# Two-layer modulated transformer with gated linear attention, differential attention and Fourier mixing

A Trainium2 kernel in Tile, and a series of changes to it. Each change is traced through the code, then its result is given.

The kernel traces two layers; in each, `mixer`, `wout` and `ffn` run as main generators while `drive` interleaves side lanes, picked by the modelled engine times `tpe`, `tdv` and `tac`. Activations, weights and most constants lie in SBUF regions addressed by offset, and PSUM is one tile `P` of eight banks. In `attention`, step `i` puts the scores of unit `i` into banks 0 to 3 on TensorE, and `soft` takes maxima on VectorE and exponentials with row sums on ScalarE, keeping the statistics in `L.sm`. VectorE combines two probability maps per unit in `weights`; in later steps the map is transposed into banks 4 and 5, copied to `WT` and multiplied with the values. Semaphores are generated from the reads and writes in traced order, and conditions such as `consts_done` and `n_post` order the lanes among themselves.

## The inputs

The reference program's inputs, by name, type and shape:

~~~text
x: float32 [1, 512, 1024]
c: float32 [1, 1024]
ctx: float32 [1, 256, 1024]
c_ctx: float32 [1024]
w_mod: float32 [2, 1024, 6144]
b_mod: float32 [2, 6144]
norm_g: float32 [2, 4, 1024]
w_in: float32 [2, 1024, 3584]
w_out: float32 [2, 1024, 1024]
hg_lb_logits: float32 [2, 2, 512]
hg_onorm: float32 [2, 128]
da_lambda: float32 [2, 4, 32]
da_subln: float32 [2, 64]
w_ffn_in: float32 [2, 1024, 5632]
w_ffn_out: float32 [2, 2816, 1024]
~~~

## The kernel

This version passes the check below. Parts that the changes do not touch are left out, as marked.

~~~python
import math
from contextlib import ExitStack
import numpy as np
import concourse.bass as bass
import concourse.tile as tile
from concourse import mybir
F32 = mybir.dt.float32
F32R = mybir.dt.float32r
U8 = mybir.dt.uint8
AF = mybir.ActivationFunctionType
ALU = mybir.AluOpType
AX = mybir.AxisListType
D = 1024
SEQ = 512
CTX = 256
T = SEQ + CTX
NT = T // 128
NTC = CTX // 128
DEPTH = 2
FF = 2816
NFF = FF // 128
EPS = 1e-6
QSCALE = 32 ** -0.5
GRID_W = 64
NW, NR = 5, 3
# ... lines 26 to 31 left out
K0 = RAW0 + NR * 1024
def lam_init(l):
    return 0.8 - 0.6 * math.exp(-0.3 * l)
class Layout:
    def __init__(self):
# ... lines 37 to 48 left out
        self.snc = self.take(2)
        self.lam = self.take(2)
        self.tot = self.take(24)
        self.st = self.take(16)
        self.st2 = self.take(12)
        self.sto = self.take(24)
        self.sta = self.take(24)
        self.mh = self.take(24)
        self.sm = self.take(32)
        self.u = self.take(768)
        self.km = self.take(512)
        self.end = self.o
    def take(self, n):
        r = self.o
        self.o += n
        return r
class Builder:
    def __init__(self, tc, ctx, ins, out):
        self.tc, self.nc, self.ins, self.out = tc, tc.nc, ins, out
        nc = self.nc
        gp = ctx.enter_context(tc.tile_pool(name="arena", bufs=1))
        pp = ctx.enter_context(tc.tile_pool(name="psum", bufs=1, space=bass.MemoryType.PSUM))
        self.L = Layout()
        self.gp = gp
        cuts = [A0, A0 + 6144, B0, B0 + 6144, C0, W0, RAW0, self.L.end]
        self.reg = [[a, b, None, None] for a, b in zip(cuts, cuts[1:])]
        for i, k in enumerate('rrfffrf'):
            self.mode(i, k)
        self.M = gp.tile([128, 7, 128], U8, name="M")
        self.P = pp.tile([128, 4096], F32, name="P")
        p0 = self.P[:, 0:1]
        self.pt, self.poff, self.pps = p0.tensor, p0.offset, p0.ap[0][0]
        self.sides = []
        self.tpe = self.tdv = self.tac = 0.0
        self.ready = {}
    def mode(self, i, k):
        a, b, _, old = self.reg[i]
        if old != k:
            t = self.gp.tile([128, b - a], F32, tag=f"reg{i}", name=f"reg{i}{k}")
            self.reg[i] = [a, b, t, k]
    def find(self, off):
        for a, b, t, _ in self.reg:
            if a <= off < b:
                return a, b, t
    def S(self, off, n):
        a, b, t = self.find(off)
        assert off + n <= b
        return t[:, off - a:off - a + n]
    def V(self, off, *dims, p0=0, np_=128):
        a, b, t = self.find(off)
        t0 = t[:, off - a:off - a + 1]
        ps = t0.ap[0][0]
        return bass.AP(t0.tensor, t0.offset + p0 * ps, [[ps, np_]] + [list(d) for d in dims])
    def B(self, b, n=512, o=0):
        return self.P[:, b * 512 + o:b * 512 + o + n]
    def PV(self, b, o, *dims):
        return bass.AP(self.pt, self.poff + b * 512 + o, [[self.pps, 128]] + [list(d) for d in dims])
    @staticmethod
    def r(ap):
        return ap.bitcast(F32R)
    @staticmethod
    def cols(ap):
        n = 1
        for d in ap.shape[1:]:
            n *= d
        return n
    def mm(self, out, lhsT, rhs, start=True, stop=True):
        n, m = self.cols(rhs), self.cols(lhsT)
        if rhs.dtype == F32R:
            self.tpe += max(0.423 * n, 55)
        elif m == 32:
            self.tpe += 0.46 * n
        elif m == 64 and n == 64:
            self.tpe += 112
        else:
            self.tpe += 425 if n < 96 else max(215, 1.69 * n)
        return self.nc.tensor.matmul(out, lhsT, rhs, start=start, stop=stop)
    def mm3(self, out, lh, ll, rh, rl, start, stop):
        r = self.r
        self.mm(out, r(lh), r(rh), start, False)
        self.mm(out, r(lh), r(rl), False, False)
        self.mm(out, r(ll), r(rh), False, stop)
    def tr(self, out, in_):
        self.tpe += 215
        self.nc.tensor.transpose(out, in_, self.S(self.L.ident, 128))
    def act(self, out, in_, func=AF.Copy, **kw):
        self.tac = max(self.tac, self.tpe) + 230 + 0.84 * self.cols(in_)
        self.nc.scalar.activation(out=out, in_=in_, func=func, **kw)
    def dve(self, n):
        self.tdv = max(self.tdv, self.tpe) + 100 + 1.04 * n
    def tt(self, out, a, b, op):
        self.dve(self.cols(out))
        self.nc.vector.tensor_tensor(out=out, in0=a, in1=b, op=op)
    def ts(self, out, a, s1, s2=None, op0=ALU.mult, op1=None):
        self.dve(self.cols(out) * 0.6)
        if op1 is None:
            self.nc.vector.tensor_scalar(out=out, in0=a, scalar1=s1, scalar2=None, op0=op0)
        else:
            self.nc.vector.tensor_scalar(out=out, in0=a, scalar1=s1, scalar2=s2, op0=op0, op1=op1)
    def stt(self, out, a, s, b, op0, op1):
        self.dve(self.cols(out))
        self.nc.vector.scalar_tensor_tensor(out=out, in0=a, scalar=s, in1=b, op0=op0, op1=op1)
    def dma(self, out, in_):
        self.nc.sync.dma_start(out=out, in_=in_)
    def rsqrt_mean(self, dst, src, n, w):
        g = self.nc.gpsimd
        g.tensor_scalar(out=dst, in0=src, scalar1=1.0 / n, scalar2=EPS, op0=ALU.mult, op1=ALU.add)
        g.tensor_tensor(out=dst, in0=dst, in1=self.S(self.L.mh, w), op=ALU.pow)
        self.tac += 500
    LAG = 300.0
    def step(self, lane):
        try:
            r = next(lane[0])
            self.ready[id(lane)] = (r or max(self.tdv, self.tac)) + self.LAG
        except StopIteration:
            lane.pop(0)
    def due(self, any_=False):
        best = None
        for lane in self.sides:
            if lane:
                t = self.ready.get(id(lane), 0)
                if (any_ or t <= self.tpe) and (best is None or t < best[0]):
                    best = (t, lane)
        return best
    def step_any(self):
        t, lane = self.due(True)
        self.tpe = max(self.tpe, t)
        self.step(lane)
    def busy(self):
        return any(self.sides)
    def drive(self, main, drain=True):
        for c in main:
# ... lines 181 to 187 left out
            while n < 4:
                b = self.due()
                if b is None:
                    break
                self.step(b[1])
# ... lines 193 to 197 left out
    def build_seq(self):
        I = self.ins
        seq = []
        def w(a):
            seq.append((a, 'w'))
        def raw(a):
            seq.append((a, 'raw'))
        def mod(l, m):
            return [I['wmod'][l, m, p] for p in range(8)]
# ... lines 207 to 233 left out
        for a, k in seq:
            self.seq.append([a, k, ns, None])
            ns += k == 'w'
        self.n_dma = self.n_proc = self.n_w = self.n_r = self.n_freed = 0
        self.extra = None
        self.slots = list(range(NR))
    tail_mods = [(0, 3), (0, 4), (0, 2)]
    def pump(self, upto=-1):
        seq, go = self.seq, True
        while go:
# ... lines 244 to 253 left out
            if (self.n_proc < self.n_dma and seq[self.n_proc][2] < self.n_freed + NW
# ... lines 255 to 259 left out
                self.act(self.r(self.S(w, 1024)), rw)
                self.tt(self.r(self.S(w + 1024, 1024)), rw, self.S(w, 1024), ALU.subtract)
                self.slots.append((it[3] - RAW0) // 1024)
                self.n_proc += 1
                go = True
    def get(self):
        while self.seq[self.n_w][1] != 'w':
            self.n_w += 1
        k = self.n_w
        self.n_w += 1
        if k >= self.n_proc:
            self.pump(k)
        assert k < self.n_proc, "stuck"
        return W0 + (self.seq[k][2] % NW) * 2048
    def done(self, n=1):
        self.n_freed += n
        self.pump()
        self.more(n)
    def raw_ready(self):
        while self.n_r < len(self.seq) and self.seq[self.n_r][1] != 'raw':
            self.n_r += 1
        return self.n_r < self.n_dma and self.tpe > self.seq[self.n_r][4] + 5000
    def left(self):
        return self.n_spread
    def get_raw(self):
        self.raw_ready()
        assert self.n_r < self.n_dma, "stuck"
        self.cur_raw = self.seq[self.n_r]
        self.n_r += 1
        return self.cur_raw[3]
    def done_raw(self):
        self.slots.append((self.cur_raw[3] - RAW0) // 1024)
        self.pump()
    def more(self, n=1):
        while n and self.extra and (self.raw_ready() or not self.left()):
            try:
                next(self.extra)
            except StopIteration:
                self.extra = None
            n -= 1
    def gemv(self, l, m, src, free, b0, b1, wr):
        L = self.L
        co = L.mod + (l * 6 + m) * 16
        for nh in range(2):
# ... lines 304 to 318 left out
            p = self.PV(b1, 0, (128, 4), (1, 2))
            self.tt(v, p, self.V(L.bcol + (l * 6 + m) * 8 + 4 * nh, (1, 4), (0, 2)), ALU.add)
            if m % 3:
                g = self.V(L.gcol + (l * 4 + (0, 0, 1, 0, 2, 3)[m]) * 8 + 4 * nh, (1, 4), (0, 2))
                self.stt(v, v, 1.0 if m % 3 == 1 else 0.0, g, ALU.add, ALU.mult)
    def gate(self, l, m, goff, tmp, b0):
        L = self.L
        for c in range(2 if l == 0 else 1):
            for nh in range(2):
                for q in range(4):
                    kc = 4 * nh + q
                    self.ts(self.S(tmp + 128 * q, 128), self.S(L.ident, 128), self.S(L.mod + (l * 6 + m) * 16 + 2 * kc + c, 1))
                self.mm(self.B(b0), self.S(L.ones, 128), self.S(tmp, 512))
                self.act(self.S(goff + c * 1024 + nh * 512, 512), self.B(b0))
                yield
    def adaln(self, t, l, i, H, xn, fulls, b0, b1, park=False):
        L = self.L
# ... lines 336 to 338 left out
        st, rs = self.S(L.st + t, 1), self.S(L.st + 6 + t, 1)
        self.act(xs, x, AF.Square, accum_out=st)
        self.rsqrt_mean(rs, st, D, 1)
        self.ts(xs, x, rs)
        yield
        bb = (b0, b1)
# ... lines 345 to 349 left out
        for hf in range(2):
            for q in range(4):
# ... lines 352 to 354 left out
                if hf == 0:
                    self.ts(o, p, A, Bc, ALU.mult, ALU.add)
                else:
                    self.act(o, p, AF.Identity, scale=A, bias=Bc)
        for hf in range(2):
            f = self.V(fulls[hf], (128, 4), (1, 128))
            hi = self.V(H + hf * 4 * T + t * 128, (T, 4), (1, 128))
            lo = self.V(H + 8 * T + hf * 4 * T + t * 128, (T, 4), (1, 128))
            self.act(self.r(hi), f)
            self.tt(self.r(lo), f, hi, ALU.subtract)
        yield
    def bank(self):
        self.bk = (self.bk + 1) % self.nbk
        return self.bk0 + self.bk
    def proj_f(self, H, segs, cb):
        w = self.get()
        for o, n in segs:
            b = self.bank()
            for kc in range(8):
                self.mm3(self.B(b, n), self.S(w + kc * 128, 128), self.S(w + 1024 + kc * 128, 128),
                         self.S(H + kc * T + o, n), self.S(H + (8 + kc) * T + o, n), kc == 0, kc == 7)
                if kc % 2:
                    yield
            cb(b, o, n)
        self.done()
    def proj_t(self, H, tiles, npc, n, cb, ok=None):
        ws = [self.get() for _ in range(npc)]
        per = 8 // npc
# ... lines 383 to 394 left out
    def oF(self, h):
        return self.RB + (h % 2) * 1536
    def oq(self, h):
        return self.RB + 9216 + (h % 2) * 768
    def oQP(self, h):
        return self.RB + 3072 + (h % 2) * 1536
    def oKS(self, h):
        return self.RB + 6144 + (h % 2) * 1536
    def osc(self, h, c):
        if h % 2 == 0:
            return self.L.u + 128 * (c - self.c0)
        return X0 + (3072 if self.l == 0 else 1536) + 128 * (c - self.c0)
    def gla_levels(self, h):
        while self.n_post < h - 1:
            yield
        L = self.L
        F, q, QP, KS = self.oF(h), self.oq(h), self.oQP(h), self.oKS(h)
        t0, nl = self.c0 * 128, T - self.c0 * 128
        KM = (X0 + 3840 if self.l == 0 else L.km) - t0
        chunks = list(range(2, NT)) if self.c0 else [0, 1, 2, 3, 4, 5]
        self.ts(self.S(KS, 2 * T), self.S(F, 2 * T), -1.0, 1.0, ALU.mult, ALU.add)
        self.tt(self.S(self.osc(h, self.c0), nl), self.S(KS + t0, nl), self.S(KS + T + t0, nl), ALU.add)
        self.tt(self.S(QP + t0, nl), self.S(q + t0, nl), self.S(F + T + t0, nl), ALU.mult)
        self.tt(self.S(QP + T + t0, nl), self.S(q + t0, nl), self.S(F + t0, nl), ALU.mult)
        def bks(lev):
            return (3 + lev % 2, 5, 256 * (lev % 2))
        def dst(lev, c, o=0, n=128):
            a, b, co = bks(lev)
            return self.B(a, n, (c - 2) * 128 + o) if c >= 2 else self.B(b, n, co + c * 128 + o)
        def groups(lev):
            a, b, co = bks(lev)
            return ([(0, 2, b, co)] if self.c0 == 0 else []) + [(2, 4, a, 0)]
        def mixed(s):
            nb0 = (T - t0) // (2 * s)
            self.act(self.V(KM + t0, (2 * s, nb0), (s, 2), (1, s)), self.V(KS + t0, (2 * s, nb0), (s + T, 2), (1, s)))
# ... lines 430 to 437 left out
        for lev in range(7):
# ... lines 439 to 453 left out
            def scores():
                for c, n, b, co in groups(lev):
                    mk = self.M[:, lev, :]
                    mk = bass.AP(mk.tensor, mk.offset, [list(mk.ap[0]), [0, n], [1, 128]])
                    self.dve(n * 128)
                    self.nc.vector.copy_predicated(self.V(self.osc(h, c), (128, n), (1, 128)), mk, self.PV(b, co, (128, n), (1, 128)))
            k0, k1 = self.V(KS, *bd), self.V(KS + T + s, *bd)
            self.tt(k0, k0, self.V(tot + 1, (2, nb), (0, s)), ALU.mult)
# ... lines 462 to 475 left out
    def gla_post(self, h):
        L = self.L
        QP, KS, KT = self.oQP(h), self.oKS(h), self.RB + 10752
# ... lines 479 to 481 left out
        def trs(b, lst, slot):
            for i, (d, c) in enumerate(lst):
                self.tr(self.B(b, 128, i * 128), self.S(KS + d * T + c * 128, 128))
            self.act(self.S(KT + slot * 128, len(lst) * 128), self.B(b, len(lst) * 128))
# ... lines 486 to 491 left out
        def U(b, i, slot, c):
            self.mm(self.B(b, 128, i * 128), self.S(KT + slot * 128, 128), self.S(VB + c * 512 + h * 128, 128))
        def chain(b, i, n, c, d, idx):
            o = self.S(KS + (d * 5 + idx) * 128, 128)
            if idx == 0:
                self.act(o, self.B(b, 128, i * 128))
            else:
                self.stt(o, self.S(KS + (d * 5 + idx - 1) * 128, 128), self.S(tot + d * 6 + c, 1),
                         self.B(b, 128, i * 128), ALU.mult, ALU.add)
        for i in range(4):
            U(6, i, i, fw[i])
# ... lines 503 to 515 left out
        for c0, n, b in [(2, 4, 6)] + ([(0, 2, 7)] if self.c0 == 0 else []):
            for c in range(c0, c0 + n):
                o = self.B(b, 128, (c - c0) * 128)
                v = self.S(VB + c * 512 + h * 128, 128)
                ops = [(self.S(self.osc(h, c), 128), v)]
                if c in fs:
                    ops.append((self.S(QP + T + c * 128, 128), self.S(KS + fs[c] * 128, 128)))
                if c in bs:
                    ops.append((self.S(QP + c * 128, 128), self.S(KS + (5 + bs[c]) * 128, 128)))
                for i, (a, bb) in enumerate(ops):
                    self.mm(o, a, bb, i == 0, i == len(ops) - 1)
            self.act(self.V(OB + c0 * 512 + h * 128, (512, n), (1, 128)), self.PV(b, 0, (128, n), (1, 128)))
            for c in range(c0, c0 + n):
                self.act(self.S(KT + (c % 4) * 128, 128), self.B(b, 128, (c - c0) * 128), AF.Square,
                         accum_out=self.S(L.sto + c * 4 + h, 1))
            yield
        self.n_post = h + 1
        z, n = self.c0 * 4 + h, NT - self.c0
        v = self.V(L.sto + z, (4, n))
        self.rsqrt_mean(v, v, 4 * 128, n)
    def prep(self, b, raw):
        RB, L = self.RB, self.L
        isq, j = b % 2, b // 2
        cos, sin, t1, t2 = RB + 6144, RB + 6656, RB + 7168, RB + 7680
        full = RB + 9728
        o0 = 256 if (isq and self.l == 1) else 0
        yield
        self.mm(self.B(6), self.S(RB + 8192, 128), self.S(raw, 512))
        self.tt(self.S(t1, 512), self.S(raw, 512), self.S(cos, 512), ALU.mult)
        self.tt(self.S(t2, 512), self.B(6), self.S(sin, 512), ALU.mult)
        self.tt(self.S(full + 256, 512), self.S(t1, 512), self.S(t2, 512), ALU.add)
        hl = RB + 10496 if j == 0 else VB + 1536 * isq
        f = self.S(full + o0, T - o0)
        self.act(self.r(self.S(hl + o0, T - o0)), f)
        self.tt(self.r(self.S(hl + T + o0, T - o0)), f, self.S(hl + o0, T - o0), ALU.subtract)
        yield
        if b == 3:
            self.stack(2, VB, 0)
        if b != 2:
            self.stack(b, hl, o0)
        self.n_prep = b + 1
    def stk(self, b):
        isq, j = b % 2, b // 2
        if j == 0:
            return self.RB + 3072 * isq
        return self.H + 3072 + 6144 * isq
    def stack(self, b, hl, o0):
        s = self.stk(b)
        parts = (0, 0, 1, 1) if b % 2 else (0, 1, 0, 1)
        for hm in range(4):
            for blk in range(4):
                src = self.V(hl + T * parts[blk] + o0, (1, T - o0), p0=32 * hm, np_=32)
                dst = self.V(s + hm * T + o0, (1, T - o0), p0=32 * blk, np_=32)
                self.nc.gpsimd.dma_start(out=self.r(dst), in_=self.r(src))
    def attention(self):
        L, RB, l = self.L, self.RB, self.l
        ATO, PR, WT = RB + 10752, RB + 6144, RB + 9216
        units = []
        for j in range(2):
            for t in list(range(NTC, NT)) + (list(range(NTC)) if l == 0 else []):
                for hh in range(2):
                    units.append((j, t, hh))
        n = len(units)
        def keys(t):
            return (T, 6) if t >= NTC else (CTX, 2)
        def sm(i, k):
            return self.S(L.sm + (i % 2) * 10 + k, 1)
        def pr(i, m):
            return PR + (i % 2) * 1536 + m * 768
        def scores(i):
            j, t, hh = units[i]
            nk, _ = keys(t)
            ks, qs = self.stk(2 * j), self.stk(2 * j + 1)
            for m in range(2):
                hm = 2 * hh + m
                qa = self.r(self.S(qs + hm * T + t * 128, 128))
                for o in range(0, nk, 512):
                    w = min(512, nk - o)
                    self.mm(self.B(2 * m, w, o), qa, self.r(self.S(ks + hm * T + o, w)))
        def soft(i):
            j, t, hh = units[i]
            nk, _ = keys(t)
            for m in range(2):
                s = self.B(2 * m, nk)
                self.dve(nk)
                self.nc.vector.tensor_reduce(out=sm(i, m), in_=s, axis=AX.X, op=ALU.max)
                self.ts(sm(i, 2 + m), sm(i, m), -QSCALE)
                self.act(self.S(pr(i, m), nk), s, AF.Exp, scale=QSCALE, bias=sm(i, 2 + m), accum_out=sm(i, 4 + m))
        def weights(u):
            j, t, hh = units[u]
            nk, kt = keys(t)
            self.nc.vector.reciprocal(out=self.S(L.sm + (u % 2) * 10 + 6, 2), in_=self.S(L.sm + (u % 2) * 10 + 4, 2))
            self.tt(sm(u, 8), sm(u, 7), self.S(L.lam + l, 1), ALU.mult)
            p0, p1 = self.S(pr(u, 0), nk), self.S(pr(u, 1), nk)
            self.ts(p1, p1, sm(u, 8))
            self.stt(p0, p0, sm(u, 6), p1, ALU.mult, ALU.subtract)
        def transposes(u):
            j, t, hh = units[u]
            nk, kt = keys(t)
            for k in range(kt):
                self.tr(self.B(4, 128, k * 128), self.S(pr(u, 0) + k * 128, 128))
        def transposed(u):
            j, t, hh = units[u]
            nk, kt = keys(t)
            wt = WT + (u % 2) * 768
            self.act(self.S(wt, min(nk, 512)), self.B(4, min(nk, 512)))
            if nk == T:
                self.dve(256)
                self.nc.vector.tensor_copy(self.S(wt + 512, 256), self.B(5, 256))
        def values(u):
            j, t, hh = units[u]
            nk, kt = keys(t)
            o = self.B(5, 128, 256 + hh * 128)
            for k in range(kt):
                self.mm(o, self.S(WT + (u % 2) * 768 + k * 128, 128),
                        self.S(X0 + k * 256 + j * 128, 128), k == 0, k == kt - 1)
            a = ATO + t * 256 + j * 128
            for q in range(2 * hh):
                o = self.B(5, 64, 256 + q * 192)
                self.act(self.S(a + 64 * q, 64), o)
                self.act(self.S(L.u + 512 + q * 64, 64), o, AF.Square, accum_out=self.S(L.sta + t * 4 + 2 * j + q, 1))
            if j and hh:
                st = self.S(L.sta + t * 4, 4)
                self.rsqrt_mean(st, st, 64, 4)
                a = self.V(ATO + t * 256, (64, 4), (1, 64))
                self.tt(a, a, self.V(L.sta + t * 4, (1, 4), (0, 64)), ALU.mult)
        for i in range(n + 3):
            if i < n:
                scores(i)
            if 2 <= i < n + 2:
                transposes(i - 2)
                transposed(i - 2)
            if i < n:
                soft(i)
            if i >= 3:
                values(i - 3)
            if 1 <= i <= n:
                weights(i - 1)
            yield
        self.att_done = True
        yield
    def mixer(self):
        l, H, RB, L = self.l, self.H, self.RB, self.L
        LAT, CTXS = (CTX, SEQ), (0, CTX)
        both = [LAT, CTXS]
        segl = both if l == 0 else [LAT]
        tiles_all = [2, 3, 4, 5, 0, 1]
        tiles_l = tiles_all if l == 0 else [2, 3, 4, 5]
        self.nbk = 3
        self.pump()
        yield from self.proj_t(H, tiles_all, 4, 512, lambda t, b: self.act(self.S(VB + t * 512, 512), self.B(b)),
                               lambda t: t in self.h1)
        yield lambda: self.consts_done
        self.mode(0 if l else 2, 'f')
        for h in range(4):
            yield lambda: self.n_lev >= h - 1
            F, q = self.oF(h), self.oq(h)
            def zc(d):
                def cb(b, o, n):
                    f = self.S(F + d * T + o, n)
                    self.act(f, self.B(b, n), AF.Tanh, scale=0.5)
                    if l:
                        self.ts(f, f, self.S(L.oml + d * 4 + h, 1), self.S(L.lb + d * 4 + h, 1), ALU.mult, ALU.add)
                    else:
                        self.ts(f, f, 0.5, 0.5, ALU.mult, ALU.add)
                return cb
            def qc(b, o, n):
                f = self.S(q + o, n)
                self.act(f, self.B(b, n), AF.Tanh, scale=0.5)
                self.stt(f, f, 1.0, self.B(b, n), ALU.add, ALU.mult)
            yield from self.proj_f(H, both, zc(0))
            yield from self.proj_f(H, both, zc(1))
            yield from self.proj_f(H, segl, qc)
            self.sides[0].append(self.gla_levels(h))
        ut, us = (X0 + 1536, T) if l == 0 else (C0, SEQ)
        uo = 0 if l == 0 else CTX
        for j in range(2):
            yield from self.proj_f(H, segl, lambda b, o, n: self.act(self.S(ut + j * us + o - uo, n), self.B(b, n)))
        yield from self.proj_t(H, tiles_all, 2, 256, lambda t, b: self.act(self.S(X0 + t * 256, 256), self.B(b, 256)))
        yield lambda: self.n_post == 4
        def gcb(t, b):
            g = self.S(L.u, 512)
            self.act(g, self.B(b), AF.Tanh, scale=0.5)
            self.stt(g, g, 1.0, self.B(b), ALU.add, ALU.mult)
            for h in range(4):
                o = self.S(OB + t * 512 + h * 128, 128)
                self.stt(o, o, self.S(L.sto + t * 4 + h, 1), self.S(L.u + h * 128, 128), ALU.mult, ALU.mult)
        yield from self.proj_t(H, tiles_l, 4, 512, gcb)
        self.mode(0 if RB == A0 else 2, 'r')
        for k in range(2):
            self.dma(self.S(RB + 6144 + 512 * k, 512), self.ins['rope'][k])
        self.dma(self.S(RB + 8192, 128), self.ins['perm'])
        raw = RB + 9216
        for b in range(4):
            def kcb(bk, o, n):
                dst = raw if o else RB + 9728
                self.act(self.S(dst, n), self.B(bk, n))
            yield lambda: self.n_prep >= b
            yield from self.proj_f(H, segl if b % 2 else both, kcb)
            self.sides[2].append(self.prep(b, raw))
# ... lines 716 to 724 left out
    def fnet(self, ut, us):
        l, L = self.l, self.L
        AB = [X0 + 3072 + 512 * t for t in range(6)] if l == 0 else [0, 0, X0 + 1536, self.RB + 10752, L.km, L.u]
# ... lines 728 to 758 left out
    def build_mix(self, t):
        L, H, l = self.L, self.H, self.l
        ATO = self.RB + 10752
# ... lines 762 to 765 left out
        for c0, n, b, sc in ((0, 4, 4, self.S(L.onc + l, 1)), (4, 2, 5, self.S(L.snc + l, 1))):
            p = self.PV(b, 0, (128, n), (1, 128))
            hi = self.V(H + c0 * T + t * 128, (T, n), (1, 128))
            lo = self.V(H + (8 + c0) * T + t * 128, (T, n), (1, 128))
            self.act(self.r(hi), p, AF.Copy, scale=sc)
            self.stt(self.r(lo), p, sc, hi, ALU.mult, ALU.subtract)
    def split_yT(self):
        H = self.H
        o, n = self.c0 * 128, T - self.c0 * 128
        y = self.V(self.yT, (self.ys, 2), (1, n))
        hi, lo = self.V(H + 6 * T + o, (T, 2), (1, n)), self.V(H + 14 * T + o, (T, 2), (1, n))
        self.act(self.r(hi), y)
        self.tt(self.r(lo), y, hi, ALU.subtract)
    def wout(self):
        l, H, L = self.l, self.H, self.L
# ... lines 781 to 790 left out
        for nh in range(2):
# ... lines 792 to 795 left out
            for i, t in enumerate(tiles):
# ... lines 797 to 806 left out
                if nh == 0:
                    self.act(self.S(OB + t * 512, 512), self.B(b))
                    self.act(self.B(7), self.B(b), AF.Square, accum_out=self.S(L.st2 + t, 1))
                else:
                    self.sides[0].append(self.wout_fin(t, b))
            self.done(4)
    def wout_fin(self, t, b):
        L = self.L
        c = 0 if t >= NTC else 1
        ss, s1 = self.S(L.st2 + t, 1), self.S(L.st2 + 6 + t, 1)
        self.act(self.S(VB + 2560, 512), self.B(b), AF.Square, accum_out=s1)
        self.nc.gpsimd.tensor_tensor(out=ss, in0=ss, in1=s1, op=ALU.add)
        self.rsqrt_mean(ss, ss, D, 1)
        y0 = self.S(OB + t * 512, 512)
        tmp = self.S(VB + 2048, 512)
        g = VB + c * 1024
        self.stt(y0, y0, ss, self.S(g, 512), ALU.mult, ALU.mult)
        self.stt(tmp, self.B(b), ss, self.S(g + 512, 512), ALU.mult, ALU.mult)
        x0, x1 = self.S(X0 + t * 1024, 512), self.S(X0 + t * 1024 + 512, 512)
        self.tt(x0, x0, y0, ALU.add)
        self.tt(x1, x1, tmp, ALU.add)
        self.n_wf += 1
        yield from self.adaln(t, self.l, 1, self.RB, VB + 2048, (L.u, OB + t * 512), 6, 7)
        self.ada.add(t)
    def ffn(self):
        l, L = self.l, self.L
# ... lines 833 to 835 left out
        YA = [C0 + 1024 * k for k in (1, 2, 4, 5, 3, 0)]
# ... lines 837 to 839 left out
        def unit(wg, wu, slot, o, n):
# ... lines 841 to 856 left out
            self.act(self.r(hi), fu)
            self.tt(self.r(lo), fu, hi, ALU.subtract)
        def ready(o, n):
            return lambda: all(t in self.ada for t in range(o // 128, (o + n) // 128))
        for gi, g in enumerate(self.groups):
# ... lines 862 to 890 left out
            for t in tiles:
                y = YA[t]
                for nh in range(2):
# ... lines 894 to 902 left out
                    else:
                        self.tt(yh, yh, self.B(b), ALU.add)
                    if last:
                        self.act(self.S(TS + 2048, 512), yh, AF.Square, accum_out=self.S(L.st2 + 6 * nh + t, 1))
                if last:
                    self.sides[0].append(self.ffn_fin(t, y, G5, TS, l, self.RB))
# ... lines 909 to 911 left out
    def spread(self):
        def src():
            self.n_spread -= 1
            return self.get_raw()
        for l, m in self.ffn_mods:
            yield from self.gemv(l, m, src, self.done_raw, 5, 5, self.L.km)
    def ffn_fin(self, t, yo, G5, TS, l, H):
        L = self.L
        c = 0 if t >= NTC else 1
        ss, s1 = self.S(L.st2 + t, 1), self.S(L.st2 + 6 + t, 1)
        self.nc.gpsimd.tensor_tensor(out=ss, in0=ss, in1=s1, op=ALU.add)
        self.rsqrt_mean(ss, ss, D, 1)
        for nh in range(2):
            y, x = self.S(yo + nh * 512, 512), self.S(X0 + t * 1024 + nh * 512, 512)
            self.stt(y, y, ss, self.S(G5 + c * 1024 + nh * 512, 512), ALU.mult, ALU.mult)
            self.tt(x, x, y, ALU.add)
            if l:
                self.dma(self.out[(t - NTC) * 128:(t - NTC + 1) * 128, nh * 512:(nh + 1) * 512], x)
        if l == 0:
            yield from self.adaln(t, 1, 0, H, TS, (TS + 1024, TS + 1536), 6, 7)
        self.h1.add(t)
        yield
    def start(self):
# ... lines 935 to 939 left out
        def load():
            nonlocal nd
            if nd < 16:
                m, p = todo[nd]
                self.dma(self.S(ring[nd % 14], 1024), I['wmod'][0, m, p])
                nd += 1
        def xin(*ts):
            for t in ts:
                self.dma(self.S(X0 + t * 1024, 1024), I['xin'][t])
        for _ in range(4):
# ... lines 950 to 959 left out
        nc.gpsimd.memset(self.S(L.mh, 24), -0.5)
        nc.gpsimd.memset(self.S(L.ones, 128), 1.0)
        nc.vector.memset(self.S(L.condT, 256), 0.0)
        self.act(self.V(L.condT, (32, 8), (1, 2)), self.V(L.u, (2, 8), (1, 2)), AF.Silu)
        nu = 0
        def src():
            nonlocal nu
            nu += 1
            return ring[(nu - 1) % 14]
        self.h1 = set()
        def tile_(t):
            tp = B0 + 8192 + 2048 * (t % 2)
            yield from self.adaln(t, 0, 0, self.H, tp, (tp + 1024, tp + 1536), 4 + 2 * (t % 2), 5 + 2 * (t % 2), True)
            self.h1.add(t)
            yield
        gens = {t: tile_(t) for t in range(NT)}
        yield from self.gemv(0, 0, src, load, 0, 1, L.km)
        for t in (2, 3):
            next(gens[t])
        xin(4, 5)
        self.pump()
        xin(0, 1)
        for t in (2, 3):
            next(gens[t])
        yield from self.gemv(0, 1, src, load, 0, 1, L.km)
        for t in (2, 3, 4, 5, 0, 1):
            self.sides[0].append(gens[t])
        self.sides[2].append(self.columns())
    def columns(self):
        L, I, nc = self.L, self.ins, self.nc
        t, mk = B0, B0 + 1024
        la = t + 32
        yield
        self.dma(self.S(L.cd, 256), I['cd'])
        self.dma(self.S(mk, 896), I['masks'])
        self.dma(self.S(L.onc, 2), I['onc'])
        self.dma(self.S(L.snc, 2), I['snc'])
        self.dma(self.S(t, 16), I['lbc'])
        dl = I['da_lambda']
        self.dma(self.S(la, 256), bass.AP(dl.tensor, dl.offset, [[0, 128], [1, 256]]))
        yield self.tpe + 12000
        nc.vector.tensor_copy(self.M.rearrange("p a b -> p (a b)"), self.S(mk, 896))
        for l in range(DEPTH):
            self.ts(self.S(L.snc + l, 1), self.S(L.snc + l, 1), 1.0 - lam_init(l))
        a0, a1 = self.S(t, 8), self.S(t + 8, 8)
        m = self.S(t + 16, 8)
        self.tt(m, a0, a1, ALU.max)
        self.tt(a0, a0, m, ALU.subtract)
        self.tt(a1, a1, m, ALU.subtract)
        self.tt(self.V(la + 256, (32, 4), (1, 32)), self.V(la, (64, 4), (1, 32)), self.V(la + 32, (64, 4), (1, 32)), ALU.mult)
        nc.vector.tensor_reduce(out=self.S(la + 384, 4), in_=self.V(la + 256, (32, 4), (1, 32)), axis=AX.X, op=ALU.add)
        self.act(self.S(t, 16), self.S(t, 16), AF.Exp)
        self.act(self.S(la + 384, 4), self.S(la + 384, 4), AF.Exp)
        self.tt(m, a0, a1, ALU.add)
        nc.vector.reciprocal(out=m, in_=m)
        self.tt(a0, a0, m, ALU.mult)
        self.tt(a1, a1, m, ALU.mult)
        lb = self.S(L.lb, 8)
        self.tt(lb, a0, a1, ALU.add)
        self.tt(lb, lb, a0, ALU.subtract)
        self.ts(self.S(L.oml, 8), lb, -0.5, 0.5, ALU.mult, ALU.add)
        self.tt(lb, lb, self.S(L.oml, 8), ALU.add)
        self.ts(self.S(L.onc, 2), self.S(L.onc, 2), 0.25)
        for l in range(DEPTH):
            o = self.S(L.lam + l, 1)
            self.tt(o, self.S(la + 384 + 2 * l, 1), self.S(la + 385 + 2 * l, 1), ALU.subtract)
            nc.vector.tensor_scalar(out=o, in0=o, scalar1=lam_init(l), scalar2=None, op0=ALU.add)
        self.consts_done = True
        yield
    def run(self):
        self.build_seq()
        self.sides = [[], [], []]
        self.bk, self.bk0, self.nbk = 0, 0, 3
        self.H, self.RB = A0, B0
        self.l = 0
        self.consts_done = False
        self.drive(self.start(), drain=False)
        for l in range(DEPTH):
            self.l = l
            self.H, self.RB = (A0, B0) if l == 0 else (B0, A0)
            self.c0 = 0 if l == 0 else NTC
            self.n_lev = self.n_post = self.n_prep = 0
            self.att_done = False
            self.drive(self.mixer())
            self.drive(self.wout(), drain=False)
            self.drive(self.ffn(), drain=l == DEPTH - 1)
VB, OB = C0 + 3072, C0
def consts():
    c = {}
    c['ident'] = np.eye(128, dtype=np.float32)
    p = np.arange(128)
    c['sel'] = ((p % 32)[:, None] == np.where(p < 2, p, 99)[None]).astype(np.float32)
    perm = np.zeros((128, 128), np.float32)
    for d in range(128):
        part = (d // 8) % 2
        perm[d + 8 if part == 0 else d - 8, d] = -1.0 if part == 0 else 1.0
    c['perm'] = perm
    s, t = p[:, None], p[None, :]
    x = s ^ t
    c['masks'] = np.stack([((x >> k) == 1) for k in range(7)], 1).astype(np.float32).reshape(128, 896)
    inv = (1.0 / (np.float32(10000.0) ** (np.arange(0, 16, 2, dtype=np.float32) / np.float32(16)))).astype(np.float32)
    tt = np.arange(SEQ)
    pos = np.stack([tt // GRID_W, tt % GRID_W]).astype(np.float32)
    d = np.arange(128) % 32
    ang = (pos[d // 16] * inv[d % 8][:, None]).astype(np.float32)
    c['rope'] = np.stack([np.cos(ang), np.sin(ang)]).astype(np.float32)
    k = np.arange(64)
    w = 2 * np.pi * ((k[:, None] * k[None]) % 64) / 64
    cd = np.zeros((128, 256))
    for g in range(2):
        r = slice(64 * g, 64 * g + 64)
        cd[r, 64 * g:64 * g + 64] = np.cos(w) / 8
        cd[r, 128 + 64 * g:128 + 64 * g + 64] = np.sin(w) / 8
    c['cd'] = cd.astype(np.float32)
    def big(n):
        a = np.arange(n)
        w = 2 * np.pi * ((a[:, None] * a[None]) % n) / n
        return np.cos(w) / math.sqrt(n), -np.sin(w) / math.sqrt(n)
    pcs = []
    for m in big(SEQ):
        m = m.reshape(2, 2, 128, SEQ).transpose(0, 2, 1, 3).reshape(2, 128, 1024)
        pcs += [m[0], m[1]]
    pcs.append(np.concatenate([m.reshape(2, 128, CTX).transpose(1, 0, 2).reshape(128, 512) for m in big(CTX)], 1))
    c['dft'] = np.stack(pcs).astype(np.float32)
    return c
def lay_out(x, c, ctx, c_ctx, w_mod, b_mod, norm_g, w_in, w_out, hg_lb_logits, hg_onorm,
            da_lambda, da_subln, w_ffn_in, w_ffn_out):
    a = consts()
    a['xin'] = np.concatenate([ctx[0], x[0]]).reshape(NT, 128, D)
    a['cond'] = np.stack([c[0].reshape(8, 128), c_ctx.reshape(8, 128)]).transpose(2, 1, 0).reshape(128, 16)
    a['wmod'] = w_mod.reshape(2, 4, 2, 128, 6, 2, 512).transpose(0, 4, 5, 1, 3, 2, 6).reshape(2, 6, 8, 128, 1024)
    a['b_mod'] = b_mod
# ... lines 1092 to 1100 left out
    def F(w):
        n = w.shape[2] // 128
        return w.reshape(2, 8, 128, n, 128).transpose(0, 3, 2, 1, 4).reshape(2, n, 128, 1024)
    def TM(w, kc):
        return w.reshape(2, 8 // kc, kc, 128, 1024 // kc).transpose(0, 1, 3, 2, 4).reshape(2, 8 // kc, 128, 1024)
# ... lines 1106 to 1116 left out
def build(arrays):
    import concourse.bacc as bacc
    nc = bacc.Bacc("TRN2", target_bir_lowering=False, num_devices=1)
    ins = {k: nc.dram_tensor(f"in_{k}", v.shape, mybir.dt.from_np(v.dtype), kind="ExternalInput").ap() for k, v in arrays.items()}
    out = nc.dram_tensor("out_0", (SEQ, D), F32, kind="ExternalOutput").ap()
    with tile.TileContext(nc) as tc, ExitStack() as ctx:
        with tc.manual_schedule():
            Builder(tc, ctx, ins, out).run()
    return nc
def kernel(**inputs):
    from concourse.bass_utils import run_bass_kernel_spmd
    arrays = lay_out(**{k: np.asarray(v) for k, v in inputs.items()})
    nc = build(arrays)
    r = run_bass_kernel_spmd(nc, [{f"in_{k}": v for k, v in arrays.items()}], core_ids=[0])
    return r.results[0]["out_0"].reshape(1, SEQ, D)
~~~

## The check

Each version is built for the chip and then run in the instruction-level simulator with its race detector on. The run must end, and the outputs must be finite and agree with the reference within bounds. A version can fail by a data race (a PSUM bank conflict among them), a semaphore race, a deadlock, NaN or inf, wrong values, a read of memory that it has not written, or a refusal by the build. The simulator fills memory that was never written with NaN and refuses most reads of bytes that still belong to an earlier tile. Tile gives a tile its slot at its first write; tiles of one tag take their slots in the order in which the code first writes them, while other ready work may be reordered; a deadlock over slots is found when the kernel is built.

## Change 1, to the kernel above

~~~diff
--- before.py
+++ after.py
@@ -579,7 +579,9 @@
         def keys(t):
             return (T, 6) if t >= NTC else (CTX, 2)
         def sm(i, k):
-            return self.S(L.sm + (i % 2) * 10 + k, 1)
+            return self.S(L.sm + (i % 2) * 8 + k, 1)
+        def rec(i, m):
+            return self.S(L.sm + 16 + 2 * (i % 8) + m, 1)
         def pr(i, m):
             return PR + (i % 2) * 1536 + m * 768
         def scores(i):
@@ -632,8 +634,9 @@
             a = ATO + t * 256 + j * 128
             for q in range(2 * hh):
                 o = self.B(5, 64, 256 + q * 192)
-                self.act(self.S(a + 64 * q, 64), o)
-                self.act(self.S(L.u + 512 + q * 64, 64), o, AF.Square, accum_out=self.S(L.sta + t * 4 + 2 * j + q, 1))
+                r0 = rec(u + q - hh, 0)
+                self.act(self.S(a + 64 * q, 64), o, AF.Copy, scale=r0)
+                self.act(self.S(L.u + 512 + q * 64, 64), o, AF.Square, scale=r0, accum_out=self.S(L.sta + t * 4 + 2 * j + q, 1))
             if j and hh:
                 st = self.S(L.sta + t * 4, 4)
                 self.rsqrt_mean(st, st, 64, 4)
@@ -1022,8 +1025,8 @@
         self.ts(self.S(L.onc, 2), self.S(L.onc, 2), 0.25)
         for l in range(DEPTH):
             o = self.S(L.lam + l, 1)
-            self.tt(o, self.S(la + 384 + 2 * l, 1), self.S(la + 385 + 2 * l, 1), ALU.subtract)
-            nc.vector.tensor_scalar(out=o, in0=o, scalar1=lam_init(l), scalar2=None, op0=ALU.add)
+            self.tt(o, self.S(la + 385 + 2 * l, 1), self.S(la + 384 + 2 * l, 1), ALU.subtract)
+            self.ts(o, o, -lam_init(l), op0=ALU.add)
         self.consts_done = True
         yield
     def run(self):
~~~

The change spaces the `sm` columns by 8, adds `rec` columns from `L.sm + 16`, has `values` scale its outputs by `rec(u + q - hh, 0)`, and negates `L.lam`, leaving `weights` as it was. Two things are to be checked: whether `weights` reads and writes the columns that `soft` and `values` use, and whether the sign of `L.lam` matches the `ALU.subtract` in `weights`.

`soft(i)` writes `sm(i, 0)` to `sm(i, 5)`. At a spacing of 8 an even unit has columns 0 to 5 of `L.sm`, and an odd unit has columns 8 to 13 with its two sums at 12 and 13. `weights` still takes the sums from `L.sm + (u % 2) * 10 + 4`, which is 4 and 5 for an even unit but 14 and 15 for an odd one.

Ahead of `weights(1)`, `attention` traces `soft(0)`, `soft(1)` and `soft(2)`, on columns 0 to 5 and 8 to 13, and `weights(0)`, on columns 6, 7 and 8. In step `i = 2` the `reciprocal` of `weights(1)` therefore reads columns 14 and 15 of `L.sm` with nothing in them.

`L.lam` now holds minus lambda, while `weights` ends in `ALU.mult, ALU.subtract`, so the second map is added instead of subtracted. That second fault only alters numbers compared at the end. `values(1)`, the first reader of `rec`, comes in step 4, so the unwritten read of step 2 is met first.

Verdict: it reads memory that it has not written, or goes out of bounds.

Result: the version read memory that it had not written, or went out of bounds.

~~~text
RuntimeError: Attempt to read data for sbuf tensor reg6f_69 (id: 12) accessed memory that's uninitialized
~~~

## Change 2, to the kernel above

~~~diff
--- before.py
+++ after.py
@@ -579,7 +579,9 @@
         def keys(t):
             return (T, 6) if t >= NTC else (CTX, 2)
         def sm(i, k):
-            return self.S(L.sm + (i % 2) * 10 + k, 1)
+            return self.S(L.sm + (i % 2) * 8 + k, 1)
+        def rec(i, m):
+            return self.S(L.sm + 16 + 2 * (i % 8) + m, 1)
         def pr(i, m):
             return PR + (i % 2) * 1536 + m * 768
         def scores(i):
@@ -604,11 +606,10 @@
         def weights(u):
             j, t, hh = units[u]
             nk, kt = keys(t)
-            self.nc.vector.reciprocal(out=self.S(L.sm + (u % 2) * 10 + 6, 2), in_=self.S(L.sm + (u % 2) * 10 + 4, 2))
-            self.tt(sm(u, 8), sm(u, 7), self.S(L.lam + l, 1), ALU.mult)
+            self.nc.vector.reciprocal(out=self.S(L.sm + 16 + 2 * (u % 8), 2), in_=self.S(L.sm + (u % 2) * 8 + 4, 2))
+            self.stt(sm(u, 6), sm(u, 4), rec(u, 1), self.S(L.lam + l, 1), ALU.mult, ALU.mult)
             p0, p1 = self.S(pr(u, 0), nk), self.S(pr(u, 1), nk)
-            self.ts(p1, p1, sm(u, 8))
-            self.stt(p0, p0, sm(u, 6), p1, ALU.mult, ALU.subtract)
+            self.stt(p0, p1, sm(u, 6), p0, ALU.mult, ALU.add)
         def transposes(u):
             j, t, hh = units[u]
             nk, kt = keys(t)
@@ -632,8 +633,9 @@
             a = ATO + t * 256 + j * 128
             for q in range(2 * hh):
                 o = self.B(5, 64, 256 + q * 192)
-                self.act(self.S(a + 64 * q, 64), o)
-                self.act(self.S(L.u + 512 + q * 64, 64), o, AF.Square, accum_out=self.S(L.sta + t * 4 + 2 * j + q, 1))
+                r0 = rec(u + q - hh, 0)
+                self.act(self.S(a + 64 * q, 64), o, AF.Copy, scale=r0)
+                self.act(self.S(L.u + 512 + q * 64, 64), o, AF.Square, scale=r0, accum_out=self.S(L.sta + t * 4 + 2 * j + q, 1))
             if j and hh:
                 st = self.S(L.sta + t * 4, 4)
                 self.rsqrt_mean(st, st, 64, 4)
@@ -644,9 +646,10 @@
                 scores(i)
             if 2 <= i < n + 2:
                 transposes(i - 2)
-                transposed(i - 2)
             if i < n:
                 soft(i)
+            if 2 <= i < n + 2:
+                transposed(i - 2)
             if i >= 3:
                 values(i - 3)
             if 1 <= i <= n:
@@ -1022,8 +1025,8 @@
         self.ts(self.S(L.onc, 2), self.S(L.onc, 2), 0.25)
         for l in range(DEPTH):
             o = self.S(L.lam + l, 1)
-            self.tt(o, self.S(la + 384 + 2 * l, 1), self.S(la + 385 + 2 * l, 1), ALU.subtract)
-            nc.vector.tensor_scalar(out=o, in0=o, scalar1=lam_init(l), scalar2=None, op0=ALU.add)
+            self.tt(o, self.S(la + 385 + 2 * l, 1), self.S(la + 384 + 2 * l, 1), ALU.subtract)
+            self.ts(o, o, -lam_init(l), op0=ALU.add)
         self.consts_done = True
         yield
     def run(self):
~~~

The change leaves the probabilities unnormalised in `weights`, folds a negated `L.lam` into one `stt`, scales by `rec` in `values`, and issues `transposed` after `soft`. Two things are to be checked: whether each `rec` column keeps its unit's reciprocal until `values` reads it, and whether `p0 + p1 * sm(u, 6)`, scaled by `rec(u, 0)`, equals the normalised difference.

`weights(u)` is traced in step `u + 1` and puts its reciprocals at `L.sm + 16 + 2 * (u % 8)`, so eight units fill columns 16 to 31 of the 32 taken. `sm` reaches column 14 at most, `sm(u, 6)` of an odd unit. `values(u)` with `hh` = 1 runs in step `u + 3` and reads `rec(u - 1, 0)` and `rec(u, 0)`, written in steps `u` and `u + 1`. Those columns are rewritten in steps `u + 8` and `u + 9`, after the read.

Call the two sums s0 and s1 and the exponentials e0 and e1. `L.lam` is the second of the two lambda exponentials in `columns` minus the first, minus `lam_init(l)`: minus lambda. `sm(u, 6)` is thus -lambda * s0 / s1, and `p0` becomes e0 - lambda * e1 * s0 / s1. The factor `r0` = 1 / s0 gives e0 / s0 - lambda * e1 / s1.

ScalarE applies `scale` before the function, by the Trainium skill's "ScalarE: Activation LUTs", so `AF.Square` sums the scaled output too. Moving `transposed` past `soft(i)` leaves banks 4 and 5 alone, since `soft` reads banks 0 to 3.

Verdict: it passes the check.

Result: the version passed the check.

## Change 3, on top of change 2

~~~diff
--- before.py
+++ after.py
@@ -646,10 +646,9 @@
                 scores(i)
             if 2 <= i < n + 2:
                 transposes(i - 2)
+                transposed(i - 2)
             if i < n:
                 soft(i)
-            if 2 <= i < n + 2:
-                transposed(i - 2)
             if i >= 3:
                 values(i - 3)
             if 1 <= i <= n:
~~~

The change issues `transposed(i - 2)` directly after `transposes(i - 2)`, so before `soft(i)` instead of after it. Two things are to be checked: whether `transposes(i - 2)` still reads its `pr` buffer before `soft(i)` overwrites it, and whether the `WT` half that `transposed(i - 2)` writes is apart from the one that `values(i - 3)` reads.

`pr(i, m)` alternates by `i % 2`, so units `i - 2` and `i` share one pair of maps. `weights(i - 2)` finishes `p0` in step `i - 1`. In step `i`, `transposes(i - 2)` reads `pr(u, 0)` on TensorE, and only afterwards is the `AF.Exp` of `soft(i)` traced, which writes that buffer on ScalarE. The read comes first in traced order, and the generated semaphore makes the write wait for it. `transposed` reads only banks 4 and 5, never `pr`, so its place relative to `soft(i)` does not touch this pair.

`WT` starts at `RB + 9216` and has two halves of 768, ending at `RB + 10752`, where `ATO` begins. `transposed(i - 2)` writes half `i % 2`, while `values(i - 3)` in the same step reads half `(i - 3) % 2`, the other one. The previous reader of the written half is `values(i - 4)`, traced in step `i - 1`; its next reader is `values(i - 2)` in step `i + 1`. For both key counts the copies cover what is read: 512 + 256 columns, or 256. Each half is filled before it is read and kept until then.

Verdict: it passes the check.

Result: the version passed the check.

## Change 4, on top of change 2

~~~diff
--- before.py
+++ after.py
@@ -1025,8 +1025,8 @@
         self.ts(self.S(L.onc, 2), self.S(L.onc, 2), 0.25)
         for l in range(DEPTH):
             o = self.S(L.lam + l, 1)
-            self.tt(o, self.S(la + 385 + 2 * l, 1), self.S(la + 384 + 2 * l, 1), ALU.subtract)
-            self.ts(o, o, -lam_init(l), op0=ALU.add)
+            self.tt(o, self.S(la + 384 + 2 * l, 1), self.S(la + 385 + 2 * l, 1), ALU.subtract)
+            nc.vector.tensor_scalar(out=o, in0=o, scalar1=lam_init(l), scalar2=None, op0=ALU.add)
         self.consts_done = True
         yield
     def run(self):
~~~

The change computes `L.lam` as the first exponential minus the second plus `lam_init(l)`, with the addition issued through `nc.vector.tensor_scalar` directly instead of `self.ts`. Two things are to be checked: whether the sign of `L.lam` is the one that the `ALU.mult`, `ALU.add` form in `weights` needs, and whether the order that `drive` picks stays valid without that step's addition to `self.tdv`.

`L.lam` becomes the first exponential minus the second, plus `lam_init(l)`: plus lambda. In the version it starts from, `weights` is written for a negated value: `self.stt(p0, p1, sm(u, 6), p0, ALU.mult, ALU.add)`, with `sm(u, 6)` equal to s0 / s1 times `L.lam`, where s0 and s1 are the two row sums. With e0 and e1 for the two maps of exponentials, `p0` is now e0 + lambda * e1 * s0 / s1. After the scale by `rec(u, 0)` in `values`, the map is e0 / s0 + lambda * e1 / s1, a sum where a difference belongs.

The norm that follows multiplies each 64-column row by one factor. The two maps come from different heads, `hm` = `2 * hh` and `2 * hh + 1`, so one factor per row cannot turn the sum into the difference.

`self.tdv` feeds the times that `step` stores in `self.ready`. The addition is still traced in `columns` after the subtraction and before `self.consts_done = True`, so the value is complete in order. It is complete with the wrong sign, and both layers mix in the wrong attention output.

Verdict: it gives wrong values.

Result: the version gave wrong values.

~~~text
output 0 (1, 512, 1024): relative error 9.352e-02 (under 2e-2 is asked for); farthest at (0, 440, 595): 2.935232400894165 for 5.485755443572998
~~~

## Change 5, to the kernel above

~~~diff
--- before.py
+++ after.py
@@ -644,9 +644,10 @@
                 scores(i)
             if 2 <= i < n + 2:
                 transposes(i - 2)
-                transposed(i - 2)
             if i < n:
                 soft(i)
+            if 2 <= i < n + 2:
+                transposed(i - 2)
             if i >= 3:
                 values(i - 3)
             if 1 <= i <= n:
~~~

The change issues `transposed(i - 2)` after `soft(i)` instead of directly after `transposes(i - 2)`. Two things are to be checked: whether banks 4 and 5 still hold the transposes of unit `i - 2` when `transposed` copies them out, and whether each half of `WT` is filled before `values` reads it and rewritten only after that read.

`transposes(i - 2)` puts two or four blocks of 128 into bank 4 and, when there are six, the last two into columns 0 to 255 of bank 5. Inside the loop the generator yields only at the end of a step, so what is traced between `transposes(i - 2)` and `transposed(i - 2)` is `soft(i)` alone. `soft(i)` reads `self.B(2 * m, nk)`, at most 768 columns from bank 0 and from bank 2, and writes `sm` and `pr` in SBUF. Banks 4 and 5 are untouched until the copies. `values(i - 3)`, traced afterwards, writes bank 5 from column 256, and a starting matmul clears status bits, not data, by the Trainium skill's "PSUM — Partial Sum Buffer".

`transposed(i - 2)` fills `WT` half `i % 2` in step `i`. `values(i - 2)` reads that half in step `i + 1`, and `transposed(i)` rewrites it in step `i + 2`. Within step `i`, `values(i - 3)` reads the other half. The new `if 2 <= i < n + 2:` has the bounds of the one around `transposes`, so all `n` units are copied, including the two in steps without a `soft`. The generated semaphores follow this traced order.

Verdict: it passes the check.

Result: the version passed the check.
